# A change to a kernel

A Trainium2 kernel in Tile. Each change is traced through the code before it is run; then its result is given, and at the end why.

## The reference

~~~python
import numpy as np
def setup_inputs():
    m, k, n = 4096, 4096, 4096
    return {
        "a": np.random.randn(m, k).astype(np.float32),
        "b": np.random.randn(k, n).astype(np.float32),
        "alpha": np.float32(0.01),
    }
def reference(a: np.ndarray, b: np.ndarray, alpha: np.float32) -> np.ndarray:
    x = np.matmul(a, b)
    return np.where(x > 0, x, alpha * x)
import numpy as _np_drawn
_drawn = setup_inputs
def setup_inputs():
    _np_drawn.random.seed(242238721)
    return _drawn()
~~~

## The kernel

This version passes the check below. Parts that the changes do not touch are left out, as marked.

~~~python
from contextlib import ExitStack
import concourse.bass as bass
import concourse.tile as tile
from concourse import mybir
from concourse._compat import with_exitstack
from concourse.masks import make_identity
P = 128
DT = mybir.dt.float16
BF16 = mybir.dt.bfloat16
FP32 = mybir.dt.float32
U32 = mybir.dt.uint32
SQUARE = mybir.ActivationFunctionType.Square
I32 = mybir.dt.int32
ADD = mybir.AluOpType.add
SUB = mybir.AluOpType.subtract
MULT = mybir.AluOpType.mult
MAX = mybir.AluOpType.max
MIN = mybir.AluOpType.min
LE = mybir.AluOpType.is_le
GE = mybir.AluOpType.is_ge
X = mybir.AxisListType.X
XY = mybir.AxisListType.XY
KC = 8
KW = KC * P
KU = 4
RUNS = [2, 1]
NT = 512
MT = 4
RM = MT * P
TURNS = [[0], [0, 1], [1, 2, 3], [2, 3]]
CACHED = 2
LAST = 1
OTHERS = (0, 3)
KEPT_T = {CACHED: 1, 0: 2, 3: 2}
EVEN = 4.0
GREATEST = 1e7
LEAST = 1.0
# ... lines 38 to 45 left out
):
    nc = tc.nc
    M, K = a.shape
# ... lines 49 to 51 left out
    G = M // (2 * RM)
    J = N // (2 * NT)
    small_pool = ctx.enter_context(tc.tile_pool(name="small", bufs=1))
    a_pool = ctx.enter_context(tc.tile_pool(name="ablk", bufs=2))
    x_pool = ctx.enter_context(tc.tile_pool(name="x", bufs=3))
    b_pool = ctx.enter_context(tc.tile_pool(name="bblk", bufs=2))
    a16_pool = ctx.enter_context(tc.tile_pool(name="a16", bufs=3))
    c_pool = ctx.enter_context(tc.tile_pool(name="c", bufs=2))
    dram_pool = ctx.enter_context(tc.tile_pool(name="kept", bufs=1, space=bass.MemoryType.DRAM))
    psum_pool = ctx.enter_context(tc.tile_pool(name="psum", bufs=1, space=bass.MemoryType.PSUM))
    ident = small_pool.tile([P, P], DT, name="ident")
    make_identity(nc, ident)
    ctx.enter_context(tc.manual_schedule())
    w = small_pool.tile([P, NT], DT, name="w")
    nc.vector.memset(w, 0.0)
    x = small_pool.tile([P, 8], FP32, name="x")
    nc.vector.memset(x, 0.0)
    b_two = [x_pool.tile([P, KC // 2, 2 * NT], FP32, name="b_in", tag="x") for _ in range(2)]
    b_in = [b_two[c // 4][:, c % 4, :] for c in range(KC)]
    a_in = x_pool.tile([P, MT, KW], FP32, name="a_in", tag="x")
# ... lines 72 to 79 left out
    wp = psum_pool.tile([P, NT], FP32, name="wp", tag="ps3")
    for _ in range(11):
        nc.tensor.matmul(wp, w[:, :P], w, start=True, stop=True)
    at = {}
    bt = {}
    def new_a(g, h, u):
        if (g, h, u) not in at:
            tag = f"a{h + 1}{u // 2 + 1}"
            at[g, h, u] = a_pool.tile([P, KC // 2, RM, 2], DT, name=tag, tag=tag)
        return at[g, h, u]
    def new_b(j, u, nt):
        if (j, u, nt) not in bt:
            tag = f"b{u // 2 + 1}{nt + 1}"
            bt[j, u, nt] = b_pool.tile([P, KC, NT], DT, name=tag, tag=tag)
        return bt[j, u, nt]
    def load_a(row, k0, kw, tiles, to, dt=DT):
        kc = kw // P
        held = []
        def fetch():
            a16 = a16_pool.tile([P, 4 * tiles, kw // 4], dt, name="a16")
            for q in range(4):
                src = a[row:row + tiles * P, k0 + q * kw // 4:k0 + (q + 1) * kw // 4]
                nc.gpsimd.dma_start(a16[32 * q:32 * q + 32], src.rearrange("(g i) w -> i g w", i=32))
            held.append(a16)
        def turn(t0=0, t1=tiles):
            parts = to(t0, t1)
            n = kc // 2 // len(parts)
            src = (held[0][:, 4 * t0:4 * t1, :].rearrange("p g w -> p (g w)").bitcast(U32)
                   .rearrange("p (g j c) -> p g c j", j=32, c=kc // 2))
            for i, part in enumerate(parts):
                nc.vector.transpose(
                    part.rearrange("p c m e -> p c (m e)").bitcast(U32)
                    .rearrange("p c (g i) -> p g c i", i=32),
                    src[:, :, i * n:(i + 1) * n, :],
                )
        turn.held = held
        return fetch, turn
    def pieces_a(g, h, u, urgent=False):
        if u >= 2 or g:
            return [whole_half(g, h, mt, u // 2) for mt in range(MT) if u % 2 == 0]
        tiles = 2 * RUNS[u]
        kw = KW // RUNS[u]
        def piece(mt, tiles, r):
            def to(t0, t1):
                rows = slice((mt + t0) * P, (mt + t1) * P)
                return [new_a(g, h, u)[:, r * kw // P // 2:(r + 1) * kw // P // 2, rows, :]]
            row = ((g * 2 + h) * MT + mt) * P
            return load_a(row, u * KW + r * kw, kw, tiles, to)
# ... lines 128 to 131 left out
    def whole_half(g, h, mt, half):
        def to(t0, t1):
            rows = slice((mt + t0) * P, (mt + t1) * P)
            return [new_a(g, h, 2 * half + k)[:, :, rows, :] for k in range(2)]
        return load_a(((g * 2 + h) * MT + mt) * P, half * 2 * KW, 2 * KW, 1, to)
    def rows_of(mat, u, c, wide, whole):
        if u >= 2 or whole:
            per = 2 * KC
            k0 = u // 2 * 2 * KW
            c += u % 2 * KC
        else:
            per = KC // RUNS[u]
            k0 = u * KW + c // per * per * P
        return mat[k0:k0 + per * P, :].rearrange("(p c) n -> p c n", p=P)[:, c % per:c % per + wide, :]
    def b_rows(j, u, c, wide, nt=None, whole=False):
        n0 = j * 2 * NT + (nt or 0) * NT
        return rows_of(b[:, n0:n0 + (2 * NT if nt is None else NT)], u, c, wide, whole)
    def load_b(j, u, c, wide, nt):
        nc.gpsimd.dma_start(new_b(j, u, nt)[:, c:c + wide, :], b_rows(j, u, c, wide, nt))
    def place(g, h, mt, j, nt):
        row = ((g * 2 + h) * MT + mt) * P
        col = (j * 2 + nt) * NT
        return out[row:row + P, col:col + NT]
    def places(g, h, mt, j, nt):
        row = ((g * 2 + h) * MT + mt) * P
        col = (j * 2 + nt) * NT
        return out[row:row + 2 * P, col:col + NT].rearrange("(m p) n -> p m n", p=P)
    def plain(t):
        return t.rearrange("p c m e -> p (c m e)").rearrange("p (c m) -> p c m", c=KC)
    def a_cols(t, c, mt, is_plain=False):
        rows = slice(mt * P, (mt + 1) * P)
        return plain(t)[:, c, rows] if is_plain else t[:, c // 2, rows, c % 2]
    def new_bank(i):
        return psum_pool.tile([P, NT], FP32, name="ps", tag=f"ps{i}")
    stats = small_pool.tile([P, 3, 2, 16], FP32, name="stats")
# ... lines 167 to 169 left out
    class Measure:
        def __init__(self, which, parts, pairs, room=None):
            self.which, self.parts, self.pairs, self.room = which, parts, pairs, room
            self.held = []
        def place(self, n):
            if self.room is not None:
                return self.room[n] if isinstance(self.room, list) else self.room[:, n]
            return a16_pool.tile([P, 2048], BF16, name="sq", tag="a16")
        def square(self, n):
            to = self.place(n)
            nc.scalar.activation(to, self.parts[n], SQUARE)
            self.held.append(to)
        def begin(self):
            for n in range(3):
                self.square(n)
        def end(self):
            total, *more = self.held
            nc.vector.tensor_add(total, total, more[0])
            self.square(3)
            nc.vector.tensor_add(total, total, more[1])
            nc.vector.tensor_add(total, total, self.held[3])
            fold(self.which, total, self.place(2), self.pairs)
    def fold(which, total, turned, pairs, weight=1.0):
# ... lines 193 to 198 left out
        r = small_pool.tile([P, 16], FP32, name="r")
        if pairs:
            nc.vector.tensor_reduce(r, turned[:, :n].rearrange("p (b k) -> p b k", k=64), axis=X, op=ADD)
        else:
            nc.vector.tensor_reduce(
                r.rearrange("p (b e) -> p b e", e=2),
                turned[:, :n].rearrange("p (b k e) -> p b e k", k=32, e=2), axis=X, op=ADD)
        if weight != 1.0:
            nc.vector.tensor_scalar(r, r, weight, None, op0=MULT)
        for n, op in enumerate((MAX, MIN, ADD)):
            nc.vector.tensor_tensor(stats[:, n, which], stats[:, n, which], r, op)
    class MeasureFirst(Measure):
        def end(self):
            for pairs, n in ((False, 0), (True, 2)):
                if n:
                    self.square(3)
                total = self.held[n]
                nc.vector.tensor_add(total, total, self.held[n + 1])
                fold(self.which, total, self.held[n + 1], pairs, 2.0)
    def halves(t):
        t = t.rearrange("p x y -> p (x y)") if len(t.shape) == 3 else t.rearrange("p c m e -> p (c m e)")
        return [t[:, :2048], t[:, 2048:]]
    def mm(ps, h, u, mt, nt, c, first, last):
        nc.tensor.matmul(
            ps, a_cols(at[0, h, u], c, mt, (h, u) == (0, 0)), bt[0, u, nt][:, c, :],
            start=first, stop=last,
        )
# ... lines 226 to 234 left out
    for i, (_, h, u, _, _) in enumerate(steps):
        made = pieces_a(0, h, u, i == 1) if i else []
        more = []
        if u not in seen:
            more = [lambda u=u, c=c, nt=nt: load_b(0, u, c, 2, nt)
                    for c in range(0, KC, 2) for nt in range(2)]
        seen.add(u)
        new.append(bool(more))
        brought = [fetch for fetch, _ in made]
        ahead_of_a = 2 if i == 4 else 0
        fetches.append(brought[:3] + more[:ahead_of_a] + brought[3:] + more[ahead_of_a:])
        turns.append([turn for _, turn in made])
    part = {}
    stores = []
    def leaky(t):
        nc.vector.scalar_tensor_tensor(t, t, alpha, t, op0=MULT, op1=MAX if alpha <= 1 else MIN)
    def spill(t, h, mt, banks):
        for nt in range(2):
            kept = part[h][:, mt, nt * NT:(nt + 1) * NT]
            if t == 0:
                if nt:
                    nc.vector.tensor_copy(kept, banks[mt, nt])
                else:
                    nc.scalar.copy(kept, banks[mt, nt])
            else:
                nc.vector.tensor_add(kept, banks[mt, nt], kept)
    def leave_first(h, mt):
        kept = part[h][:, mt, :]
        leaky(kept)
        row = (h * MT + mt) * P
        if h == 0:
            nc.sync.dma_start(out[row:row + P, :2 * NT], kept)
        else:
            stores.append((out[row:row + P, :2 * NT], kept))
    runs = RUNS[0]
    rw = per * P
    a_rounded = a_pool.tile([P, MT, KW], DT, name="a_rounded", tag="a22")
# ... lines 272 to 285 left out
    def round_a(i, r, tiles):
        k = slice(r * rw, (r + 1) * rw)
        nc.vector.tensor_copy(a_rounded[:, i:i + tiles, k], a_in[:, i:i + tiles, k])
    def turn_a(i, r, tiles):
# ... lines 290 to 293 left out
        else:
            tag = "ps7" if r else f"ps{4 + i}"
            turned = psum_pool.tile([P, per, 2 if r else 1, P], DT, name="turned", tag=tag)
# ... lines 297 to 310 left out
    def round_b(i):
        for nt, copy in ((0, nc.scalar.copy), (1, nc.vector.tensor_copy)):
            copy(new_b(0, 0, nt)[:, i, :], b_in[i][:, nt * NT:(nt + 1) * NT])
    there = {"a": [], "b": []}
    waiting = []
# ... lines 316 to 318 left out
    def mm0(mt, c, nt, stop=False):
        if (mt, nt) == (MT - 1, 1) and not open_bank["late"]:
            late.append(c)
            return
        started = (mt, nt) in banks
        if not started:
            banks[mt, nt] = new_bank(2 * mt + nt)
        mm(banks[mt, nt], 0, 0, mt, nt, c, not started, stop)
    def work(keep=0):
        now = waiting[:len(waiting) - keep]
        del waiting[:len(now)]
        for nt in range(2):
            for mt, c in now:
                mm0(mt, c, nt)
    def ahead(n):
        return next(m for m in range(len(order) - n) if order[n + 1 + m][0] == "b")
# ... lines 335 to 357 left out
    room = x_pool.tile([P, 4, KC // 2 * RM], BF16, name="room", tag="x")
    part[0] = x_pool.tile([P, MT, 2 * NT], FP32, name="part", tag="x")
# ... lines 360 to 373 left out
    c_rooms = [c_pool.tile([P, 2048], BF16, name="sq", tag=f"c{n % 2}") for n in range(4)]
# ... lines 375 to 377 left out
    for i in range(1, len(steps)):
# ... lines 379 to 381 left out
        if i == 4:
            groups[0][0].sort(key=lambda x: (x[1] // 2, x[0] == MT - 1))
        if i == 1:
            head = KC // RUNS[u]
# ... lines 386 to 397 left out
        if first:
            banks = {(mt, nt): new_bank(2 * mt + nt) for mt in range(MT) for nt in range(2)}
            if h not in part:
                part[h] = x_pool.tile([P, MT, 2 * NT], FP32, name="part", tag="x")
        for g, (todo, leaves) in enumerate(groups):
# ... lines 403 to 407 left out
            for piece, turn in enumerate(following):
                if where[piece] == g:
                    turn()
            if leaves is not None and (i != 5 or g == 1):
                spill(t, h, leaves, banks)
            if leaves is not None and t and i != 5:
                leave_first(h, leaves)
        if i == 3:
            for m in first_columns:
                m.begin()
        if i == 4:
            for m in first_columns:
                m.end()
        if i == 5:
            for mt in range(MT):
                leave_first(h, mt)
        if i == 5:
            first_measure = Measure(0, halves(at[0, 1, 0]) + halves(at[0, 1, 1]), True, room)
            first_measure.begin()
        if i == 6:
            first_measure.end()
    kept = dram_pool.tile([2, KU * KW, NT], DT, name="kept")
    kept_t = {(name, j): dram_pool.tile([2, P, KC * NT], DT, name=f"kept_{name}_{j}")
              for name in ("t3", "t2") for j in KEPT_T}
    kept_half = {j: dram_pool.tile([2, 2, P, KC * NT], DT, name=f"kept_half{j}") for j in (LAST, *OTHERS)}
    regions = [(0, j) for j in range(1, J)]
    regions += [(g, j) for g in range(1, G) for j in ([2, 0, 3, 1] if g < G - 1 else [2, 0, 1, 3])]
    def fetch_b(i, quads, ks):
        if i >= len(regions):
            return
        for half, nt in quads:
            for k in ks:
                fetch_unit(i, 2 * half + k, nt)
    def move_t(name, j, t, k, out, queue=nc.sync):
        ends = kept_t[name, j][k], t.rearrange("p c n -> p (c n)")
        queue.dma_start(*(ends if out else ends[::-1]))
    def fetch_unit(i, u, nt, later=False):
        g, j = regions[i]
        half = u // 2
        t = b_pool.tile([P, KC, NT], DT, name="b", tag=f"b{half + 1}{nt + 1}")
        have_b[i, u, nt] = t
        if later:
            nc.vector.memset(t[:, :1, :1], 0.0)
        if g > KEPT_T.get(j, G) and (half, nt) == (0, 1):
            move_t("t3", j, t, u, False)
        elif g and j == CACHED:
            nc.sync.dma_start(t, rows_of(kept[nt], u, 0, KC, True))
        elif half and (g and j == LAST or g > 1 and j in OTHERS):
            nc.sync.dma_start(t.rearrange("p c n -> p (c n)"), kept_half[j][u - 2, nt])
        else:
# ... lines 458 to 467 left out
    def flat(t):
        if t is first_a:
            return plain(t).rearrange("p (c e) m -> p c m e", e=2)
        return t.rearrange("p c m e -> p (c m e)")
    def like(t, other):
        return t if other is first_a else t.rearrange("p c m e -> p (c m e)")
    def a_sum(to, x0, x1, op):
        if x0 is first_a or x1 is first_a:
            f = lambda t: flat(t) if t is first_a else t
        else:
            f = flat
        nc.vector.tensor_tensor(f(to), f(x0), f(x1), op)
    def new_s(g, name):
        t = whole_s[g, name] = x_pool.tile([P, 2, KC // 2, RM, 2], DT, name=name, tag="x")
        for k in range(2):
            s[g, name, k] = t[:, k]
        return t
    def sum_a(g, name):
        blk = lambda h, half, k: at[g, h, 2 * half + k]
        if name != "s3" and (g, name, 0) not in s:
            new_s(g, name)
        for k in range(2):
            if name == "s1":
                a_sum(s[g, "s1", k], blk(1, 0, k), blk(1, 1, k), ADD)
            elif name == "s2":
                a_sum(s[g, "s2", k], s[g, "s1", k], blk(0, 0, k), SUB)
            elif name == "s3":
                s[g, "s3", k] = blk(1, 0, k)
                a_sum(s[g, "s3", k], blk(0, 0, k), blk(1, 0, k), SUB)
            else:
                a_sum(s[g, "s4", k], blk(0, 1, k), s[g, "s2", k], SUB)
    def operand(g, name, k):
        if name[0] == "s":
            return s[g, name, k]
        return at[g, int(name[1]) - 1, 2 * (int(name[2]) - 1) + k]
    def b_sum(to, x0, x1, op):
        f = lambda t: t.rearrange("p c n -> p (c n)")
        nc.vector.tensor_tensor(f(to), f(x0), f(x1), op)
    def measure(i, which, x, y):
        if which:
            tiles = [have_b[i, 2 * x + k, y] for k in ((1, 0) if regions[i][0] else (0, 1))]
        else:
            tiles = [at[regions[i][0], x, 2 * y + k] for k in range(2)]
        parts = halves(tiles[0]) + halves(tiles[1])
        if tiles[0] is first_a:
            return MeasureFirst(which, parts, None)
        return Measure(which, parts, not which)
    junk = small_pool.tile([P, NT], BF16, name="junk")
    rows_made = []
    def square_rows(piece, n, to):
        for q in range(4):
            nc.scalar.activation(junk, piece[:, q, :], SQUARE, accum_out=to[:, 4 * n + q:4 * n + q + 1])
    def note_rows(but=0):
        while len(rows_made) > but:
            r = rows_made.pop(0)
            for n, op in enumerate((MAX, MIN, ADD)):
                nc.vector.tensor_tensor(stats[:, n, 0], stats[:, n, 0], r, op)
    def judge(line):
        ends = small_pool.tile([P, 3, 2], FP32, name="ends")
        for n, op in enumerate((MAX, MIN, ADD)):
            nc.vector.tensor_reduce(ends[:, n], stats[:, n], axis=X, op=op)
        lines = dram_pool.tile([P, 6], FP32, name="lines")
        nc.sync.dma_start(lines, ends.rearrange("p n w -> p (n w)"))
        nc.sync.dma_start(line, lines.rearrange("p k -> (p k)").rearrange("(o k) -> o k", o=1))
        yield
        by = line.rearrange("o (p n w) -> o n w p", n=3, w=2)
        most, least, total, ok, more = (
            small_pool.tile([1, 2], FP32, name=name) for name in ("most", "least", "total", "ok", "more"))
        for t, n, op in ((most, 0, MAX), (least, 1, MIN), (total, 2, ADD)):
            nc.vector.tensor_reduce(t, by[:, n], axis=X, op=op)
        nc.vector.tensor_scalar(more, least, EVEN, None, op0=MULT)
        nc.vector.tensor_tensor(ok, most, more, LE)
        for t, limit, op in ((most, GREATEST, LE), (least, LEAST, GE), (total, 1e30, LE)):
            nc.vector.tensor_scalar(more, t, limit, None, op0=op)
            nc.vector.tensor_tensor(ok, ok, more, MULT)
        good = small_pool.tile([1, 1], I32, name="good")
        nc.vector.tensor_tensor(good, ok[:, :1], ok[:, 1:], MULT)
        yield good
    A11, A12, A22 = (0, 0, 0), (0, 0, 1), (0, 1, 1)
    B11, B12, B21, B22 = ((1, half, nt) for half in range(2) for nt in range(2))
    EARLY = {
        (1, 3): [B11], (1, 1): [B11], (2, 3): [B21], (2, 1): [B12], (3, 0): [B21], (3, 1): [B21],
    }
    MEASURED = {
        (0, 1): (None, [A11, B22], B12, B11), (0, 2): (B21, [B22, A22], B12, A12),
        (3, 0): (B22, [], None, None), (3, 3): (B22, [], None, None),
    }
    PRODUCTS = [("a11", 0, 0), ("a12", 1, 0), ("s2", 0, 0), ("s3", 0, 1), ("s1", 0, 0), ("a22", 1, 0), ("s4", 1, 1)]
    HALF = NT // 2
    QUARTER = KC * HALF
    kept_s2 = dram_pool.tile([2, P, KC * RM], DT, name="kept_s2")
    kept_q = {name: dram_pool.tile([4, P, QUARTER], DT, name=f"kept_q{name}") for name in ("a22", "s4", "s1", "a11")}
    FIRST = {(2, 3), (3, 1), (3, 3)}
    kept_s3 = dram_pool.tile([P, QUARTER], DT, name="kept_s3")
    kept_x21 = {name: dram_pool.tile([P, QUARTER], DT, name=f"kept_x{name}") for name in ("a22", "s4")}
    side = 0
    def a_quarter(t):
        return t.rearrange("p (c m e) -> p c m e", m=HALF, e=2)
    def b_quarter(t):
        return t.rearrange("p (c n) -> p c n", n=HALF)
    def quarters_of_b(i, half, nt):
        return {(k, n): have_b[i, 2 * half + k, nt][:, :, n * HALF:(n + 1) * HALF]
                for k in range(2) for n in range(2)}
    def quarters_of_a(g, name):
        return {(h, k): operand(g, name, k)[:, :, h * HALF:(h + 1) * HALF, :] for h in range(2) for k in range(2)}
    def t3_of_b(y):
        nc.vector.tensor_tensor(y[0, 1], y[1, 1], y[0, 1], SUB)
    def sums_of_b(y, to, some=(2, 4, 1)):
        tt = nc.vector.tensor_tensor
        f = lambda n: b_quarter(to[n])
        if 2 in some:
            tt(f(2), y[0, 1], y[0, 0], ADD)
        if 4 in some:
            tt(f(4), y[1, 0], f(2), SUB)
        if 1 in some:
            tt(f(1), y[1, 1], f(2), SUB)
    def sums_of_a(g, name, room, some=(1, 2, 3, 4), made=None):
        x = {key: q.rearrange("p c m e -> p c (m e)") for key, q in quarters_of_a(g, name).items()}
        made = {} if made is None else made
        def make(n, x0, x1, op):
            if n not in some:
                return
            made[n] = room(n)
            f = lambda t: made[t].rearrange("p (c m) -> p c m", m=2 * HALF) if isinstance(t, int) else x[t]
            nc.vector.tensor_tensor(f(n), f(x0), f(x1), op)
            nc.sync.dma_start(kept_q[name][n - 1], made[n])
        make(1, (1, 0), (1, 1), ADD)
        make(2, 1, (0, 0), SUB)
        make(3, (0, 0), (1, 0), SUB)
        make(4, (0, 1), 2, SUB)
    def x21(g, name):
        return operand(g, name, 0)[:, :, HALF:, :]
    def by_chunk(t):
        return t.rearrange("p c m e -> p c (m e)") if len(t.shape) == 4 else t.rearrange("p (c m) -> p c m", m=2 * HALF)
    def keep_x21(g, name):
        if g < G - 1:
            nc.sync.dma_start(by_chunk(kept_x21[name]), by_chunk(x21(g, name)))
    def load_x21(g, name):
        if g:
            for c in range(KC // 2):
                nc.sync.dma_start(by_chunk(x21(g, name))[:, c], by_chunk(kept_x21[name])[:, c])
    def sums_of_s3(g, some, room=None):
        x = {key: by_chunk(q) for key, q in quarters_of_a(g, "s3").items()}
        rooms = s3_rooms(g)
        sx = {n: by_chunk(room) for n, room in rooms.items()}
        for n in some:
            if n == 4:
                sx[4] = by_chunk(room)
            x0, x1, op = {1: (x[1, 0], x[1, 1], ADD), 2: (sx[1], x[0, 0], SUB),
                          3: (x[0, 0], x[1, 0], SUB), 4: (x[0, 1], sx[2], SUB)}[n]
            nc.vector.tensor_tensor(sx[n], x0, x1, op)
            if n == 4:
                nc.sync.dma_start(kept_s3, room)
    def s3_rooms(g):
        return {1: x21(g, "a22"), 2: x21(g, "s4"), 3: x21(g, "s3")}
    def load_sums(name, to, which, queue=nc.sync):
        for n in which:
            queue.dma_start(to[n], kept_q[name][n - 1])
    def quarter_product(xq, yq, to, first=False, by_row=False, banks=1):
        order = [(c, m) for c in range(KC) for m in range(2)]
        if by_row:
            order = [(c, m) for m in range(2) for c in range(KC)]
        for c, m in order:
            rows = slice(m * P, (m + 1) * P)
            nc.tensor.matmul(
                to[m], xq[:, c // 2, rows, c % 2], yq[:, c, :],
                start=first and c == 0 and m < banks, stop=c == KC - 1, skip_group_check=True,
            )
    def into(bank):
        return [bank[:, m * HALF:(m + 1) * HALF] for m in range(2)]
    def pair(bank):
        return bank.rearrange("p (m n) -> p m n", m=2)
    def new_a16(_=None):
        return a16_pool.tile([P, QUARTER], DT, name="q16", tag="a16")
    def load_s2(g, k, later=False):
        t = s[g, "s2", k]
        if later:
            nc.vector.memset(t[:, 0, :1, :1], 0.0)
        nc.sync.dma_start(t.rearrange("p c m e -> p (c m e)"), kept_s2[k])
    def keep_s2(g):
        for k in range(2):
            nc.sync.dma_start(kept_s2[k], s[g, "s2", k].rearrange("p c m e -> p (c m e)"))
    def next_a(g, h, half):
        made = [p for k in range(2) for p in pieces_a(g, h, 2 * half + k)]
        return made
    in_quarters = False
    Y, Z = [4, 5, 6, 7], [0, 1, 2, 3]
    for i, (g, j) in enumerate(regions):
# ... lines 656 to 659 left out
        B = lambda half, nt, k: have_b[i, 2 * half + k, nt]
        in_first = (g, j) in FIRST
        if in_first:
            shared_bank = Z[1]
            Y, Z = [Z[2], Z[3], Y[0], Z[0]], [Y[1], Y[2], Z[1], Y[3]]
        else:
            Y, Z = Z, Y
        def keep_half():
            for nt in range(2):
                for k in ks:
                    nc.sync.dma_start(kept_half[j][k, nt], B(1, nt, k).rearrange("p c n -> p (c n)"))
        def product(n, banks, first):
            name, half, nt = PRODUCTS[n]
            if in_first:
                for k in ks:
                    for q in (0, 1, 3, 2):
                        for c in range(KC):
                            for m, to in enumerate(into(banks[q])):
                                nc.tensor.matmul(
                                    to, a_cols(operand(g, name, k), c, q // 2 * 2 + m),
                                    B(half, nt, k)[:, c, q % 2 * HALF:(q % 2 + 1) * HALF],
                                    start=False, stop=(k, c) == (ks[-1], KC - 1), skip_group_check=True,
                                )
                return
            ks_here = (0, 1) if n == 0 and second_of_group else ks
            todo = [(k, c) for k in ks_here for c in range(KC)]
            order = [(mt, k, c) for k, c in todo for mt in range(MT)]
            if n == 0 or n == 2 and in_fourth:
                order[-16:] = [(mt, k, c) for mt in range(MT) for k, c in todo[-4:]]
            elif n == 1:
                order[:16] = [(mt, k, c) for mt in range(MT) for k, c in todo[:4]]
            if n == 0 and late_s2:
                order = [(mt, k, c) for k in ks_here for mts in ((0, 1), (2, 3)) for c in range(KC) for mt in mts]
            for mt, k, c in order:
                t = operand(g, name, k)
                nc.tensor.matmul(
                    banks[mt], a_cols(t, c, mt, t is first_a), B(half, nt, k)[:, c, :],
                    start=first and (k, c) == todo[0], stop=(k, c) == todo[-1], skip_group_check=not first,
                )
        def new_c(side):
            pairs = [c_pool.tile([P, 2, NT], FP32, name="c", tag=f"c{side}") for _ in range(2)]
            return pairs, [pairs[mt // 2][:, mt % 2, :] for mt in range(MT)]
        def onto(y, r, n):
            if in_first:
                return into(y[2 * r + n])
            return [y[2 * r + m][:, n * HALF:(n + 1) * HALF] for m in range(2)]
        def pieces(pairs, banks):
            if in_first:
                return [(pairs[q // 2][:, :, q % 2 * HALF:(q % 2 + 1) * HALF], pair(banks[q])) for q in range(4)]
            return [(pairs[mt // 2][:, mt % 2, :], banks[mt]) for mt in range(MT)]
        def keep(banks, side):
            pairs, kept = new_c(side)
            for to, bank in pieces(pairs, banks):
                nc.scalar.copy(to, bank)
            return pairs, kept
        def add_pieces(pairs, banks):
            for to, bank in pieces(pairs, banks):
                nc.vector.tensor_add(to, bank, to)
        def fourth_in_quarters(banks, tq, sx):
            pairs, kept = new_c(side)
            b = quarters_of_b(i, 0, 1)
            x = quarters_of_a(g, "s3")
            one, other, third, fourth = banks
            t = lambda n: b_quarter(tq[n])
            block = lambda r, n: pairs[r][:, :, n * HALF:(n + 1) * HALF]
            quarter_product(x[0, 1], b[1, 0], into(fourth), True)
            quarter_product(x[0, 0], b[0, 0], into(one), True)
# ... lines 727 to 737 left out
        def fourth_by_seeds(banks, tq, sx, sq, late, pairs):
            b = quarters_of_b(i, 0, 1)
            x = quarters_of_a(g, "s3")
            chain, shared, one, other = banks
            t = lambda n: b_quarter(tq[n])
            block = lambda r, n: pairs[r][:, :, n * HALF:(n + 1) * HALF]
            quarter_product(x[0, 0], b[0, 0], into(chain), True)
            nc.scalar.copy(one, chain)
# ... lines 746 to 750 left out
            for n in (2, 3):
                sq[n] = new_a16()
            load_sums("a22", sq, (2, 3))
            quarter_product(sx[3], b[0, 1], into(chain))
            nc.scalar.copy(one, chain)
# ... lines 756 to 758 left out
            sq[4] = sq["room"] = late
            load_sums("a22", sq, (4,))
            quarter_product(x[1, 1], t(4), into(one))
            nc.scalar.copy(block(1, 0), pair(one))
            return [(block(r, 1), pair(shared)) for r in (1, 0)]
        def fifth_in_quarters(y, banks, tq, sx, pairs, between):
            b = quarters_of_b(i, 0, 0)
            x = quarters_of_a(g, "s1")
            chain, shared = banks[:2]
            t = lambda n: b_quarter(tq[n])
            onto_y = lambda r, n: onto(y, r, n)
            def copied(r, n, bank):
                room = pairs[r][:, :, n * HALF:(n + 1) * HALF]
                nc.scalar.copy(room, pair(bank))
                return room
            def more(r, n, room):
                if in_first:
                    nc.vector.tensor_add(pair(y[2 * r + n]), pair(y[2 * r + n]), room)
                    return
                for m, to in enumerate(onto_y(r, n)):
                    nc.vector.tensor_add(to, to, room[:, m])
# ... lines 780 to 796 left out
            last = copied(1, 1, chain)
            if in_first:
                more(1, 0, last)
                more(1, 1, last)
# ... lines 801 to 804 left out
        def sixth_in_quarters(pairs, banks, v_pairs, v, y, tq, sq):
            b = quarters_of_b(i, 1, 0)
            x = quarters_of_a(g, "a22")
            chain, shared, one, other = banks
            t = lambda n: b_quarter(tq[n])
            sx = lambda n: a_quarter(sq[n])
            next_t, next_s = {}, {}
            y7 = quarters_of_b(i, 1, 1)
            def more(r, n, t):
                block = pairs[r][:, :, n * HALF:(n + 1) * HALF]
                nc.vector.tensor_add(block, pair(t), block)
            def following(n, room=None):
                next_s[n] = new_a16() if room is None else room
                load_sums("s4", next_s, (n,), nc.scalar)
            quarter_product(x[0, 0], b[0, 0], into(chain), True)
            nc.scalar.copy(one, chain)
# ... lines 821 to 826 left out
            nc.scalar.copy(other, chain)
            following(2)
            sums_of_b(y7, next_t, (2,))
            quarter_product(x[0, 1], b[1, 0], into(one))
            more(0, 0, one)
            for r in (0, 1):
                more(r, 1, shared)
            next_t[4] = tq[2]
            if not final:
                sums_of_b(y7, next_t, (4,))
            quarter_product(sx(3), b[0, 1], into(chain))
            nc.scalar.copy(one, chain)
            more(1, 1, chain)
            following(1, sq.get("last"))
            quarter_product(sx(4), b[1, 1], into(other))
            more(0, 1, other)
            following(3, sq.get("room"))
            quarter_product(x[1, 1], t(4), into(one))
            more(1, 0, one)
            next_t[1] = tq[4]
            sums_of_b(y7, next_t, (1, 4) if final else (1,))
            return next_t, next_s
        def seventh_in_quarters(y, one, other, tq, sq, between):
            pairs, kept = new_c(side)
            b = quarters_of_b(i, 1, 1)
            x = quarters_of_a(g, "s4")
            t = lambda n: b_quarter(tq[n])
            sx = lambda n: a_quarter(sq[n])
            block = lambda r, n: pairs[r][:, :, n * HALF:(n + 1) * HALF]
            quarter_product(x[0, 1], b[1, 0], onto(y, 0, 0))
            quarter_product(x[0, 0], b[0, 0], into(one), True)
            nc.scalar.copy(block(0, 0), pair(one))
            quarter_product(sx(4), b[1, 1], onto(y, 0, 1))
            next(between)
            quarter_product(x[1, 1], t(4), onto(y, 1, 0))
            next(between)
            quarter_product(sx(2), t(2), into(one))
            nc.scalar.copy(block(0, 1), pair(one))
            next(between)
            quarter_product(sx(1), t(1), into(other), True)
            next(between)
            nc.vector.tensor_add(block(0, 1), pair(other), block(0, 1))
            quarter_product(sx(3), b[0, 1], into(one))
            next(between)
            for n in (1, 0):
                nc.scalar.copy(block(1, n), pair(one))
            nc.vector.tensor_add(block(1, 1), pair(other), block(1, 1))
            add_pieces(pairs, y)
            return pairs
        def nothing():
            while True:
                yield
        def for_the_first(tq, sq, first_t, first_s):
            y1 = quarters_of_b(i + 1, 0, 0)
            tt = nc.vector.tensor_tensor
            f = lambda n: b_quarter(first_t[n])
            first_s[1] = new_a16()
            load_sums("a11", first_s, (1,))
            yield
            first_s[2] = tq[4]
            load_sums("a11", first_s, (2,))
            yield
            first_t[3], first_t[2] = new_a16(), tq[2]
            tt(f(3), y1[1, 1], y1[0, 1], SUB)
            tt(f(2), f(3), y1[0, 0], ADD)
            yield
            first_t[1], first_s[3] = new_a16(), tq[1]
            tt(f(1), y1[1, 1], f(2), SUB)
            load_sums("a11", first_s, (3,))
            yield
            first_s[4] = sq[3]
            load_sums("a11", first_s, (4,))
            yield
        def first_in_quarters(y, shared, z, tq, sq):
            room = new_c(side)[0][1][:, :, :HALF]
            b = quarters_of_b(i, 0, 0)
            x = quarters_of_a(g, "a11")
            one, other, third, chain = y
            t = lambda n: b_quarter(tq[n])
            sx = lambda n: a_quarter(sq[n])
            quarter_product(x[0, 0], b[0, 0], into(chain), True)
            nc.scalar.copy(one, chain)
            quarter_product(sx(1), t(1), into(shared), True)
            nc.scalar.copy(room, pair(shared))
            tq[4] = new_a16()
            nc.vector.tensor_tensor(t(4), b[1, 0], t(2), SUB)
            quarter_product(sx(2), t(2), into(chain))
            nc.scalar.copy(other, chain)
            quarter_product(x[0, 1], b[1, 0], into(one))
            nc.scalar.copy(z[0], one)
            quarter_product(sx(3), t(3), into(chain))
            nc.scalar.copy(third, chain)
            nc.vector.tensor_add(pair(chain), pair(chain), room)
            quarter_product(sx(4), b[1, 1], into(other))
            nc.vector.tensor_add(pair(other), pair(other), room)
            quarter_product(x[1, 1], t(4), into(third))
            z[2] = new_bank(Z[2])
            for to, bank in ((3, chain), (1, other), (2, third)):
                nc.scalar.copy(z[to], bank)
        def seventh_at_the_end(y, one, other, tq, sq, one_more):
            pairs, kept = new_c(side)
            b = quarters_of_b(i, 1, 1)
            x = quarters_of_a(g, "s4")
            t = lambda n: b_quarter(tq[n])
            sx = lambda n: a_quarter(sq[n])
            block = lambda r, n: pairs[r][:, :, n * HALF:(n + 1) * HALF]
            part = lambda t, n: t[:, n * HALF:(n + 1) * HALF]
            of_y = lambda mt, n: onto(y, mt // 2, n)[mt % 2]
            ones = [part(bank, 0) for bank in (one, one_more)]
            def more(mt, n, bank):
                nc.vector.tensor_add(part(kept[mt], n), bank, part(kept[mt], n))
            quarter_product(x[0, 0], b[0, 0], ones, True, banks=2)
            for m in range(2):
                nc.scalar.copy(part(kept[m], 0), ones[m])
            for mt in (2, 3):
                nc.scalar.copy(part(kept[mt], 1), of_y(mt, 1))
            quarter_product(x[0, 1], b[1, 0], onto(y, 0, 0))
            for mt in range(2):
                more(mt, 0, of_y(mt, 0))
            leaky(block(0, 0))
            quarter_product(sx(2), t(2), ones)
            for m in range(2):
                nc.scalar.copy(part(kept[m], 1), ones[m])
            quarter_product(sx(1), t(1), into(other), True)
            for r in (1, 0):
                nc.vector.tensor_add(block(r, 1), pair(other), block(r, 1))
# ... lines 953 to 965 left out
                leaky(part(kept[mt], 0))
            return even, [(place(g, 0, mt, j, 1), kept[mt]) for mt in range(MT)]
        def add(acc, banks):
            for to, bank in zip(acc, banks):
                nc.vector.tensor_add(to, bank, to)
        def add_v():
            for to, more in zip(u2_pairs, v_pairs):
                f = lambda t: t.rearrange("p m n -> p (m n)")
                nc.vector.tensor_add(f(to), f(to), f(more))
        def leave(pairs, h, nt, some=(0, 1)):
            for r, t in enumerate(pairs):
                if r not in some:
                    continue
                leaky(t.rearrange("p m n -> p (m n)"))
                nc.sync.dma_start(places(g, h, 2 * r, j, nt), t)
        if i == 0:
            for u, nt in ((2, 0), (2, 1), (3, 0), (3, 1)):
                fetch_unit(0, u, nt)
            for to, kept_part in stores:
                nc.gpsimd.dma_start(to, kept_part)
            sum_a(g, "s1")
            sum_a(g, "s2")
        coming = {}
        if turning:
            for h in range(2):
                for half in range(2):
                    coming[h, half] = next_a(g + 1, h, half)
        def fetch_a(h, half, n):
            if n == 0:
                coming["rows", h, half] = small_pool.tile([P, 16], FP32, name="rows", tag=f"rows{half}")
            coming[h, half][n][0]()
        def square_a(h, half, n):
            square_rows(coming[h, half][n][1].held[0], n, coming["rows", h, half])
            if n == MT - 1:
                rows_made.append(coming["rows", h, half])
        def turn_a_in(h, half, n):
            coming[h, half][n][1]()
            square_a(h, half, n)
        def bring_a(h, half, some=range(MT)):
            if turning:
                for n in some:
                    fetch_a(h, half, n)
                    turn_a_in(h, half, n)
        y = [new_bank(Y[mt]) for mt in range(MT)]
        z = [None if in_first and mt == 2 else new_bank(Z[mt]) for mt in range(MT)]
        middle, late_ones, fifth, sixth = MEASURED.get((g, j), (None, [], None, None))
        middle = middle and measure(i, *middle)
        late_ones = [measure(i, *x) for x in late_ones]
        first_of_group = i == 0 or regions[i - 1][0] != g
        in_quarters = g > 0 and not turning
        in_fourth = in_quarters and not first_of_group
        next_first = not final and regions[i + 1] in FIRST
        second_of_group = in_fourth and regions[i - 2][0] != g
        early = [measure(i, *block) for block in EARLY.get((g, j), [])]
        at_once, afterwards = ([], early) if in_first else (early[:1], early[1:])
        for m in at_once:
            m.begin()
        if first_of_group and g:
            keep_s2(g)
        if in_first:
            shared = new_bank(shared_bank)
            first_in_quarters(y, shared, z, first_t, first_s)
            new_s(g, "s2")
            load_s2(g, ks[0])
        else:
            product(0, y, True)
        if second_of_group:
            sums_of_s3(g, (2,))
        for m in at_once:
            m.end()
        if not in_first:
            for mt in range(MT):
                nc.scalar.copy(z[mt], y[mt])
        if second_of_group:
            sums_of_a(g, "s1", new_a16)
        for m in afterwards:
            m.begin()
        have_t2 = g > KEPT_T.get(j, G)
        if have_t2:
            for k in ks:
                t = have_b[i, k, 0] = b_pool.tile([P, KC, NT], DT, name="b", tag="b11")
                move_t("t2", j, t, k, False, nc.scalar)
        if middle:
            middle.begin()
        for k in ks:
            if have_t2:
                if late_s2:
                    load_s2(g, ks[1], True)
                break
            b_sum(B(0, 1, k), B(1, 1, k), B(0, 1, k), SUB)
            if late_s2 and k == ks[0]:
                load_s2(g, ks[1], True)
            b_sum(B(0, 0, k), B(0, 1, k), B(0, 0, k), ADD)
            if g == KEPT_T.get(j):
                move_t("t3", j, B(0, 1, k), k, True)
                move_t("t2", j, B(0, 0, k), k, True)
        if middle:
            middle.end()
        for m in afterwards:
            m.end()
        if final:
            judged = judge(a16_pool.tile([1, P * 6], FP32, name="line", tag="a16"))
            next(judged)
        if g == 1 and j in OTHERS:
            keep_half()
        note_rows()
        a11_sums = first_of_group and g in [of for of, _ in FIRST]
        made = {}
        if a11_sums:
            sums_of_a(g, "a11", new_a16, (1, 2, 3), made)
        if first_of_group:
            sum_a(g, "s3")
            if g:
                sum_a(g, "s4")
        if a11_sums:
            sums_of_a(g, "a11", new_a16, (4,), made)
        bring_a(0, 0, range(1 if g else 4))
        product(1, z, False)
        if turning and g:
            b_sum(B(1, 0, ks[0]), B(1, 0, ks[0]), B(0, 0, ks[0]), SUB)
            t3_of_b(quarters_of_b(i, 0, 1))
            bring_a(0, 0, [1, 2])
        u1_pairs, _ = keep(z, side)
        leave(u1_pairs, 0, 0)
        if g:
            bring_a(0, 0, [3])
        if in_fourth:
            for k in ks:
                b_sum(B(1, 0, k), B(1, 0, k), B(0, 0, k), SUB)
        if final:
            good = next(judged)
        if (g, j) == (0, LAST):
            keep_half()
        if i == 0:
            sum_a(g, "s4")
        for k in [] if in_fourth else ks[1:] if turning and g else ks:
            b_sum(B(1, 0, k), B(1, 0, k), B(0, 0, k), SUB)
        if turning and g:
            for n in range(3):
                fetch_a(0, 1, n)
        if first_of_group and g:
            keep_x21(g, "s4")
            sums_of_a(g, "s4", new_a16)
        if not g:
            bring_a(0, 1)
        if in_fourth:
            s5 = {n: new_a16() for n in (4, 2, 1)}
            load_sums("s1", s5, (4, 2, 1))
        product(2, y, False)
        if late_ones:
            late_ones[0].begin()
        u2_pairs, u2 = keep(y, 1 - side)
        if g:
            t = x_pool.tile([P, 4, QUARTER], DT, name="q", tag="x")
        if in_fourth:
            s5[3] = t[:, 3]
            load_sums("s1", s5, (3,))
        if turning and g:
            tq, sx4 = {2: t[:, 0], 4: t[:, 1], 1: t[:, 2]}, t[:, 3]
            sums_of_b(quarters_of_b(i, 0, 1), tq, (2, 4, 1))
            nc.sync.dma_start(sx4, kept_s3)
        for k in ks:
            halves_of = [slice(None)]
            if in_fourth and k == ks[1]:
                halves_of = [slice(n * HALF, (n + 1) * HALF) for n in range(2)]
            for n in halves_of:
                to, x1 = B(0, 0, k)[:, :, n], B(1, 1, k)[:, :, n]
                if len(halves_of) == 1:
                    b_sum(to, x1, to, SUB)
                else:
                    nc.vector.tensor_tensor(to, x1, to, SUB)
            if in_fourth and k == ks[0]:
                y7 = quarters_of_b(i, 0, 1)
                t3_of_b(y7)
        if late_ones:
            late_ones[0].end()
        if in_quarters and first_of_group:
            sq = {4: t[:, 3]}
            sums_of_a(g, "a22", lambda n: sq.setdefault(n, sq[4] if n == 4 else new_a16()))
            sq["room"] = t[:, 3]
            keep_x21(g, "a22")
        z = [new_bank(Z[mt]) for mt in range(MT)]
        def s3_fourth(room):
            if second_of_group:
                sums_of_s3(g, (4,), room)
            else:
                nc.sync.dma_start(room, kept_s3)
        if in_fourth:
# ... lines 1154 to 1159 left out
            def for_the_fourth():
                tq[2] = new_a16()
                sums_of_b(y7, tq, (2,))
                yield
                tq[1] = new_a16()
                sums_of_b(y7, tq, (1,))
                s3_fourth(t[:, 0])
                yield
                sq[1] = new_a16()
                load_sums("a22", sq, (1,))
                tq[4] = t[:, 2]
                sums_of_b(y7, tq, (4,))
# ... lines 1172 to 1200 left out
        else:
            product(3, z, True)
            v_pairs, v = keep(z, side)
        if in_quarters and first_of_group:
            tq = {2: t[:, 0], 1: t[:, 1], 4: t[:, 2]}
        fetch_b(i + 1, [(0, 1)], (1, 0) if in_fourth else (0, 1) if turning and g else ks)
        if turning:
# ... lines 1208 to 1214 left out
            fetch_a(1, 0, 3)
            load_x21(g, "a22")
            load_x21(g, "s4")
        for m in late_ones[1:]:
            m.begin()
            m.end()
        if in_quarters and first_of_group:
            t3_of_b(quarters_of_b(i, 1, 0))
            sums_of_b(quarters_of_b(i, 1, 0), tq)
# ... lines 1224 to 1227 left out
        if turning:
            new_s(g + 1, "s1")
        if in_quarters:
            banks = [new_bank(Z[n]) for n in range(MT)]
# ... lines 1232 to 1239 left out
        if fifth:
            fifth = measure(i + 1, *fifth)
            fifth.begin()
            fifth.end()
        if not in_fourth:
            fetch_b(i + 1, [(0, 0)], ks)
# ... lines 1246 to 1259 left out
        if sixth:
            sixth = measure(i + sixth[0], *sixth)
            sixth.begin()
            sixth.end()
        if turning:
            note_rows()
            fetch_a(1, 1, 3)
            coming[1, 1][3][1]()
            for name in ("s1", "s2"):
                sum_a(g + 1, name)
        if in_quarters:
            if first_of_group:
                sums_of_s3(g, (1, 3))
            rest = y, new_bank(Z[3]), new_bank(Z[2]), tq, sq
            if final:
                even, last = seventh_at_the_end(*rest, new_bank(Z[1]))
            else:
                first_t, first_s = {}, {}
                between = for_the_first(tq, sq, first_t, first_s) if next_first else nothing()
                kept_c = seventh_in_quarters(*rest, between)
                fetch_b(i + 1, [(1, 1)], (1, 0))
# ... lines 1281 to 1292 left out
    back = dram_pool.tile([MT, P, NT], FP32, name="back")
    about_to_leave = 2 * regions[-1][0], 2 * regions[-1][1] + 1
    with tc.If(even == 0):
        for m in range(M // RM):
            a_blocks = []
            for u in range(KU):
                t = a_pool.tile([P, KC // 2, RM, 2], BF16, name="a", tag=f"a{u // 2 + 1}{m % 2 + 1}")
                for mt in range(0, MT, 2):
                    to = lambda t0, t1: [t[:, :, (mt + t0) * P:(mt + t1) * P, :]]
                    fetch, turn = load_a((m * MT + mt) * P, u * KW, KW, 2, to, BF16)
                    fetch()
                    turn()
                a_blocks.append(t)
            for n in range(N // NT):
                banks = [new_bank(n % 2 * 4 + mt) for mt in range(MT)]
                cols = slice(n * NT, (n + 1) * NT)
                for u in range(KU):
                    t = b_pool.tile([P, KC, NT], BF16, name="b", tag=f"b{u // 2 + 1}{n % 2 + 1}")
# ... lines 1311 to 1318 left out
                for mt in range(MT):
                    t = c_pool.tile([P, 2, NT], FP32, name="c", tag=f"c{side}")[:, 0]
# ... lines 1321 to 1329 left out
_INS = ['a', 'b', 'alpha']
_OUTS = [((4096, 4096), 'float32')]
_NUMBERS = {'alpha': 0.009999999776482582}
def kernel(**inputs):
# ... lines 1334 to 1340 left out
    for name in _INS:
# ... lines 1342 to 1348 left out
        args.append(nc.dram_tensor(f"in_{name}_dram", a.shape, _mybir.dt.from_np(a.dtype), kind="ExternalInput").ap())
    for i, (shape, dtype) in enumerate(_OUTS):
        dt = _mybir.dt.from_np(_np.dtype(dtype))
        args.append(nc.dram_tensor(f"out_{i}_dram", shape, dt, kind="ExternalOutput").ap())
# ... lines 1353 to 1358 left out
~~~

## The check

Each version is built for the chip and then run in the instruction-level simulator with its race detector on. The run must end, and the outputs must be finite and agree with the reference within bounds. A version can fail by a data race, a semaphore race, a deadlock, NaN or inf, wrong values, a read of memory that it has not written, or a refusal by the build. The simulator fills memory that was never written with NaN and refuses most reads of bytes that still belong to an earlier tile. Tile gives a tile its slot at its first write; tiles of one tag take their slots in the order in which the code first writes them, while other ready work may be reordered; a deadlock over slots is found when the kernel is built.

## Change 1, to the kernel above

~~~diff
--- before.py
+++ after.py
@@ -556,8 +556,8 @@
     HALF = NT // 2
     QUARTER = KC * HALF
     kept_s2 = dram_pool.tile([2, P, KC * RM], DT, name="kept_s2")
-    kept_q = {name: dram_pool.tile([4, P, QUARTER], DT, name=f"kept_q{name}") for name in ("a22", "s4", "s1", "a11")}
-    FIRST = {(2, 3), (3, 1), (3, 3)}
+    kept_q = {name: dram_pool.tile([4, P, QUARTER], DT, name=f"kept_q{name}") for name in ("a22", "s4", "s1")}
+    FIRST = {(1, 0), (1, 3), (2, 3), (3, 0), (3, 1), (3, 3)}
     kept_s3 = dram_pool.tile([P, QUARTER], DT, name="kept_s3")
     kept_x21 = {name: dram_pool.tile([P, QUARTER], DT, name=f"kept_x{name}") for name in ("a22", "s4")}
     side = 0
@@ -878,13 +878,15 @@
                 yield
         def for_the_first(tq, sq, first_t, first_s):
             y1 = quarters_of_b(i + 1, 0, 0)
+            x1 = {key: by_chunk(q) for key, q in quarters_of_a(g, "a11").items()}
             tt = nc.vector.tensor_tensor
             f = lambda n: b_quarter(first_t[n])
+            fx = lambda n: by_chunk(first_s[n])
             first_s[1] = new_a16()
-            load_sums("a11", first_s, (1,))
+            tt(fx(1), x1[1, 0], x1[1, 1], ADD)
             yield
             first_s[2] = tq[4]
-            load_sums("a11", first_s, (2,))
+            tt(fx(2), fx(1), x1[0, 0], SUB)
             yield
             first_t[3], first_t[2] = new_a16(), tq[2]
             tt(f(3), y1[1, 1], y1[0, 1], SUB)
@@ -892,10 +894,10 @@
             yield
             first_t[1], first_s[3] = new_a16(), tq[1]
             tt(f(1), y1[1, 1], f(2), SUB)
-            load_sums("a11", first_s, (3,))
+            tt(fx(3), x1[0, 0], x1[1, 0], SUB)
             yield
             first_s[4] = sq[3]
-            load_sums("a11", first_s, (4,))
+            tt(fx(4), x1[0, 1], fx(2), SUB)
             yield
         def first_in_quarters(y, shared, z, tq, sq):
             room = new_c(side)[0][1][:, :, :HALF]
@@ -1017,7 +1019,8 @@
         next_first = not final and regions[i + 1] in FIRST
         second_of_group = in_fourth and regions[i - 2][0] != g
         early = [measure(i, *block) for block in EARLY.get((g, j), [])]
-        at_once, afterwards = ([], early) if in_first else (early[:1], early[1:])
+        have_t2 = g > KEPT_T.get(j, G)
+        at_once, afterwards = ([], early) if in_first or have_t2 else (early[:1], early[1:])
         for m in at_once:
             m.begin()
         if first_of_group and g:
@@ -1038,13 +1041,12 @@
                 nc.scalar.copy(z[mt], y[mt])
         if second_of_group:
             sums_of_a(g, "s1", new_a16)
-        for m in afterwards:
-            m.begin()
-        have_t2 = g > KEPT_T.get(j, G)
         if have_t2:
             for k in ks:
                 t = have_b[i, k, 0] = b_pool.tile([P, KC, NT], DT, name="b", tag="b11")
                 move_t("t2", j, t, k, False, nc.scalar)
+        for m in afterwards:
+            m.begin()
         if middle:
             middle.begin()
         for k in ks:
@@ -1069,16 +1071,10 @@
         if g == 1 and j in OTHERS:
             keep_half()
         note_rows()
-        a11_sums = first_of_group and g in [of for of, _ in FIRST]
-        made = {}
-        if a11_sums:
-            sums_of_a(g, "a11", new_a16, (1, 2, 3), made)
         if first_of_group:
             sum_a(g, "s3")
             if g:
                 sum_a(g, "s4")
-        if a11_sums:
-            sums_of_a(g, "a11", new_a16, (4,), made)
         bring_a(0, 0, range(1 if g else 4))
         product(1, z, False)
         if turning and g:
~~~

### Trace

1. The diff, hunk by hunk.
 - `kept_q` loses `"a11"`. `FIRST` gains (1,0), (1,3), (3,0).
 - `for_the_first` replaces four `load_sums("a11", ...)` by `tensor_tensor` on VectorE into the same `first_s` rooms (tag a16, `tq[4]`, `tq[1]`, `sq[3]`).
 - `have_t2` moves up, and `at_once` becomes empty when `in_first or have_t2`.
 - `afterwards` begins after the `t2` loads (tag b11), not before.
 - The `a11_sums` blocks go, and with them seven a16 allocations and the stores to `kept_q["a11"]`.

2. Removed name. Readers of `kept_q["a11"]` were the four loads and the `sums_of_a(g, "a11", ...)` calls. All are gone in printed lines; `sums_of_a` is otherwise called for "s1", "s4", "a22". No `KeyError` follows from what is printed.

3. Region order with G = 4, J = 4: (0,1) (0,2) (0,3), then (1,2) (1,0) (1,3) (1,1), (2,2) (2,0) (2,3) (2,1), (3,2) (3,0) (3,1) (3,3). So `next_first` now holds at (1,2), (1,0), (2,0), (3,2), (3,0), (3,1). Two of these, (1,2) and (3,2), open a group, which is new.

4. New operands. `x1` is a11 as `[P, 4, 512]`: `by_chunk` merges m=256 and e=2. `fx(n)` views a 2048-element room as `(c m)` with m=512, giving `[P, 4, 512]` too. fp16 SBUF inputs and output are legal on VectorE. The formulas match `sums_of_a`: 1 = x10+x11, 2 = (1)-x00, 3 = x00-x10, 4 = x01-(2).

5. Is a11 intact then? Writers of tag a11 are next-group turns, reached only when turning; `sum_a` for "s3" overwrites `blk(1, 0, k)`, and `s3_rooms` are inside a22, s4 and s3. None is a11. It is whole when these sums read it.

6. Are the reused rooms free? `first_s[2] = tq[4]` follows the product with `t(4)`; `first_t[2] = tq[2]` follows `sx(2), t(2)`; `first_s[3] = tq[1]` follows `sx(1), t(1)`; `first_s[4] = sq[3]` follows `sx(3)`. `fx(1)` is read by sum 2 while its own tile lives, and `fx(2)` by sum 4 likewise. In order.

7. Does the opening region supply those keys? `tq = {2:..., 1:..., 4:...}` and `sq` are printed; `sixth_in_quarters` is partly left out and lines 1232-1239 wholly, so the hand-over is unseen there. Not a finding.

8. (1,0) and (3,0) as second of group and in first. `first_in_quarters` replaces `product(0, ...)`, then `sums_of_s3(g, (2,))` reads room 1, made by `sums_of_s3(g, (1, 3))` in the previous region, and writes `x21(g, "s4")` after the seventh product. `sums_of_a(g, "s1", new_a16)` takes a16 tiles after the last use of `first_t[3]`, `first_t[1]` and `tq[4]`. Nothing blocks.

9. (1,3), early [B11]. Previously `at_once` finished before the b sums; now `afterwards.begin()` squares parts 0-2, the b sums turn `B(0, 0, k)` into t2, and `end()` squares part 3 (second half of k=0) afterwards. Does this spoil the judgement? For normal data t2 has variance 3, so a folded sum has mean (1+1+1+3)/4 = 1.5 times the others. With the pairless reduce of 32 and parts added, the spread adds roughly a quarter to each end, so the ratio is about 2.5, below `EVEN = 4.0`. `fold` is partly left out, but the fall-back seems not to be taken. The measurement is wrong without an evident effect on the output.

10. (3,0), early [B21]. `KEPT_T[0] = 2`, so `have_t2` is true; the region is also in `FIRST`. Hence `at_once = []`, `afterwards = [m]`. But `MEASURED[(3, 0)]` gives `middle` = B22 as well. Before, `m` began and ended before `middle.begin()`. Now the code runs `m.begin()`, `middle.begin()`, `middle.end()`, `m.end()`.

11. Slots for that. `measure` builds `Measure(which, parts, not which)` with room None, so every square writes `a16_pool.tile(..., tag="a16")`, and the pool has `bufs=3`. `m.begin()` fills three: m0, m1, m2. `middle.begin()` writes x0, needing a fourth. m0, m1 and m2 are read by the adds of `m.end()`, so no slot frees before those.

12. Can those adds run early? On VectorE the code places `middle.end()`'s adds and fold ahead of `m.end()`'s adds. The add of x0 and x1 needs the ScalarE squares, which need slots that only m's adds free, and these sit behind it on the same engine. The Trainium skill states that ScalarE and VectorE queues are strict FIFO, so with that queue order the cycle is closed.

13. Could the builder hoist m's adds? `m0 += m1` and `m0 += m2` are ready once m's squares are done; hoisting both would free two slots, and middle could then proceed. Yet the body is under `tc.manual_schedule()`, and `load_s2(..., later)` puts a memset into VectorE's stream to time a load, which suggests the written order is kept. `have_t2` makes the loop break, so no b sum intervenes.

14. Other pairs: (3,3) has `middle` but no early; (3,1), (2,3) and (1,3) have early but no `middle`. Only (3,0) overlaps two measures.

15. Weighing. The a11 sums and the (1,3) measurement seem harmless. The overlap at (3,0) asks for a fourth a16 tile while three wait on later adds. The forecast is a slot deadlock found at build, with the remaining doubt lying in whether ready adds are hoisted.

Verdict before the run: it deadlocks (chance of passing: 32 in 100).

### Result

The version deadlocked.

~~~text
DeadlockException: Deadlock detected!
Tile b_11454 (needed by I-11455, InstDMACopy from kernel.py::459) is waiting for a slot of tag 'b11' of pool 'bblk' (bufs=2); all of that tag's slots are held by b_10977, b_10979.
Tile sq_10987 (needed by I-10988, InstActivation from kernel.py::180) is waiting for a slot of tag 'a16' of pool 'a16' (bufs=3); all of that tag's slots are held by sq_10981, sq_10983, sq_10985.
If the tiles on a line above must be live at the same time, raise bufs= for their tag or give some of them another tag.
  line 1349, in kernel: with _tile.TileContext(nc) as tc:
~~~

## Trying a fix

Steps 10 to 12 found it: sq_10981, sq_10983 and sq_10985 fill a16's three slots, and sq_10987 is `middle`'s first square. b_11454's wait on b11 likely follows. Ending each measure before `middle.begin()` and the b sums also mends step 9's late square at (1, 3).

~~~diff
--- before.py
+++ after.py
@@ -1048,4 +1048,5 @@
         for m in afterwards:
             m.begin()
+            m.end()
         if middle:
             middle.begin()
@@ -1064,6 +1065,4 @@
         if middle:
             middle.end()
-        for m in afterwards:
-            m.end()
         if final:
             judged = judge(a16_pool.tile([1, P * 6], FP32, name="line", tag="a16"))
~~~

One measure at a time needs at most three a16 slots: its first adds free the slots for the fourth square and for the fold. The t2 loads stay ahead of the measure, and at (1, 3) all four squares now precede the in-place sums. The deadlock may have hidden a fault in the new hand-over from the opening regions (1, 2) and (3, 2), whose code is partly left out; that is the main doubt. Chance of passing: 77 in 100.

The patched version passed the check.

The run confirms that closing the first measure before the second removes the deadlock; the patched version was not run on a chip. The patch cures the fault. It gives up the overlap of the measure's first three squares, on ScalarE, with the b sums, on VectorE, at (1, 3), (2, 3) and (3, 1). At (2, 3) and (3, 1), where B21 is measured, that is more order than needed. The mend of (1, 3) was not tested alone.

## Why change 1 failed

The deciding rules are those of the check's statement and the message, that tiles of a tag take slots in written order and that a slot frees only after its holder's last use, together with step 13's: under `tc.manual_schedule()` VectorE keeps the written order, with `m.end()`'s adds behind `middle.end()`'s. Before the change (3,0) was not in `FIRST`, so `at_once` held the measure and ended it before `middle` began.

On a chip. The build stops while the instructions are being ordered, so no program exists and nothing reaches a chip.

The trace in hindsight. The forecast was right, and steps 10 to 12 decided it.

Step 1 is false in "seven a16 allocations": the removed calls make (1, 2, 3) and then (4), four per opening region, eight over groups 2 and 3 of the old `FIRST`.

Step 13 rested on a guess that written order is kept; the message bears it out. Step 7 rested on left-out lines, and step 5 on `turning`, whose definition is left out.

The patched version keeps the VectorE a11 sums, so that doubt is settled for the simulator. It ends the measure at (1,3) before the b sums.

To carry over. When a change moves a two-part routine that holds all slots of a tag between its begin and its end, list every loop trip on which another user of that tag begins in between, and check that, for each write of the second that needs a slot, an instruction that frees one neither depends on that write nor stands, in its engine's written order, behind it or behind work that depends on it.
